# A change to a kernel

A Trainium2 kernel in raw Bass. Each change is traced through the code before it is run; then its result is given, and at the end why.

## The inputs

From the reference program:

~~~python
D_MODEL = 1024
BATCH = 1
SEQ = 256
DEPTH = 2
GRID_W = 64
Q_BLOCK = 128
EPS = 1e-6
MIN_FORGET = 1e-20
A_HEADS = 6
A_KV_HEADS = 2
A_GROUP = A_HEADS // A_KV_HEADS
A_HEAD_DIM = 64
A_AXIS_DIM = A_HEAD_DIM // 2
ROPE_THETA = 10000.0
A_WIDTH = A_HEADS * A_HEAD_DIM
A_KV_WIDTH = A_KV_HEADS * A_HEAD_DIM
B_HEADS = 4
B_HEAD_DIM = 48
B_V_DIM = 2 * B_HEAD_DIM
B_QK_WIDTH = B_HEADS * 2 * B_HEAD_DIM
B_WIDTH = B_HEADS * B_V_DIM
C_HEADS = 4
C_KEY_DIM = 64
C_VAL_DIM = 64
C_KEY_WIDTH = C_HEADS * C_KEY_DIM
C_VAL_WIDTH = C_HEADS * C_VAL_DIM
C_CHUNK = 16
D_MIX = A_WIDTH + B_WIDTH + C_VAL_WIDTH
IN_SPLITS = (A_WIDTH, A_KV_WIDTH, A_KV_WIDTH,
             B_QK_WIDTH, B_QK_WIDTH, B_WIDTH,
             C_KEY_WIDTH, C_KEY_WIDTH, C_KEY_WIDTH, C_VAL_WIDTH, C_VAL_WIDTH)
IN_COLS = A_WIDTH + 2 * A_KV_WIDTH + 2 * B_QK_WIDTH + B_WIDTH + 3 * C_KEY_WIDTH + 2 * C_VAL_WIDTH
D_FF = 2816
CONV_W = 3
HEAD_DIM = 64
D_MIX_2 = D_MODEL
D_FF_2 = 2752
NEG_INF = -1e30
def setup_inputs(seed=0):
    out = dict(first_inputs(seed))
    for name, value in second_inputs(seed + 1).items():
        if name != "x":
            out[name + "_2"] = value
    return out
def setup_inputs(seed=0):
    import zlib
    import numpy as np
    out = dict(_drawn_inputs(seed))
    spreads = {}
    factors = {'a_q_norm': 8.0,
     'a_k_norm': 8.0,
     'b_q_norm': 4.32,
     'b_k_norm': 4.499,
     'b_sub_norm': 4.035,
     'c_lb_logits': 3.246,
     'c_out_norm': 6.294,
     'conv_b': 3.641,
     'ev_conv_b_2': 4.69,
     'ev_ln_g_2': 3.803,
     'ev_ln_b_2': 22.419,
     'ev_q_norm_g_2': 8.0,
     'ev_k_norm_g_2': 8.0,
     'ev_sinks_2': 200.0,
     'od_q_norm_g_2': 8.0,
     'od_k_norm_g_2': 8.0,
     'od_pool_scale_2': 9.214}
    for name, (base, spread) in spreads.items():
        noise = np.random.default_rng([zlib.crc32(name.encode()), seed]).standard_normal(out[name].shape)
        drawn = base * np.exp(spread * noise) if base else spread * noise
        out[name] = __import__('jax').numpy.asarray(drawn.astype(out[name].dtype))
    for name, factor in factors.items():
        out[name] = (out[name] * factor).astype(out[name].dtype)
    return out
~~~

## The kernel

This version passes the check below. Parts that the changes do not touch are left out, as marked.

~~~python
import math
import numpy as np
P = 128
D = 1024
SEQ = 256
DC = D // P
FC = 22
KD = FC // 2
RING = 4
EPS = 1e-6
PHASES = [("mix1", 0), ("ffn1", 0), ("mix1", 1), ("ffn1", 1), ("ffn2", 0), ("even", 0),
          ("ffn2", 1), ("ffn2", 2), ("odd", 0), ("ffn2", 3)]
# ... lines 13 to 16 left out
PRM = {}
# ... lines 18 to 27 left out
C_ID, C_PERM, C_ONE, C_BLK, C_COS, C_SIN, C_INV = 0, 128, 256, 384, 512, 768, 1024
# ... lines 29 to 32 left out
def shape_constants():
# ... lines 34 to 40 left out
    row, col = t // 64, t % 64
# ... lines 42 to 64 left out
    def __init__(self, rows, d, bias, v, vw, chunk, base, cnt=None, sink=None, h=0):
        self.rows, self.d, self.bias, self.v, self.vw = rows, d, bias, v, vw
        self.chunk, self.base, self.cnt, self.sink, self.h = chunk, base, cnt, sink, h
def build_program(nc, xin, wa, wb, prm_d, row_d, const_d, bias_d, mask_d, pw_d, out):
# ... lines 69 to 86 left out
    with ctx:
# ... lines 88 to 98 left out
        mh, ml = mx[:, 0, :], mx[:, 1, :]
# ... lines 100 to 106 left out
        acc = sb("acc", [P, SEQ])
        rstd = sb("rstd", [P, SEQ])
# ... lines 109 to 128 left out
        gb = [ctx.enter_context(nc.psum_tensor(f"gb{n}", [P, 512], f32)) for n in range(4)]
        mb = [ctx.enter_context(nc.psum_tensor(f"mb{n}", [P, 512], f32)) for n in range(4)]
# ... lines 131 to 140 left out
        ones = con[:, C_ONE:C_ONE + P]
        def yc(c, n=1):
            return y[:, c * SEQ:(c + n) * SEQ]
        def pair(ap):
            return ap.rearrange("p (a b) -> p a b", a=2)
        def mc(buf, c, n=1):
            return buf[:, c * SEQ:(c + n) * SEQ]
        def every_other(c):
            return view(y[:, c * SEQ:c * SEQ + 1], [[2 * SEQ, 4], [1, SEQ]])
        def col(name, n=0):
            return prm[:, PRM[name] + n:PRM[name] + n + 1]
# ... lines 152 to 166 left out
        s_gu, s_guh, s_gul = sem("hidden_ready"), sem("hidden_hi_ready"), sem("hidden_lo_ready")
        s_acc, s_ss, s_lg = sem("squares_summed"), sem("x_sum_ready"), sem("x_log_ready")
        s_hh, s_hl, s_rs = sem("h_hi_ready"), sem("h_lo_ready"), sem("rstd_ready")
        s_tab, s_gs, s_up = sem("tables_loaded"), sem("gate_normed"), sem("act_scaled")
        s_gl, s_gadd, s_vl, s_vadd = sem("gate_low_copied"), sem("gate_added"), sem("value_low_copied"), sem("value_added")
        s_dch, s_pch = sem("vector_step"), sem("gpsimd_step")
        s_eps, s_ini, s_inie = sem("eps_set"), sem("start_values"), sem("start_exps")
        NAMES = ("qk_squared qk_sums qk_log qk_rsd qk_normed v_transposed v_tokens scores maxima exps "
# ... lines 175 to 181 stand in the diff
            kind, l = PHASES[n]
            return {"mix1": ("n1", 8 * l), "ffn1": ("nf", 8 * l), "even": ("n2", 8), "odd": ("n2", 32),
                    "ffn2": ("n2", 8 * (0, 2, 3, 5)[l % 4])}[kind]
        def qk_groups(kind, l):
            if kind == "mix1":
                return ([(0, [("aq", l), ("aq", l)], 64), (2, [("aq", l), ("ak", l)], 64)] +
                        [(M1_B + 2 * h, [("bq", l), ("bk", l)], 48) for h in range(4)])
            if kind == "even":
                return [(9, [("ek", 0), ("eq", 0)], 64), (11, [("eq", 0), ("eq", 0)], 64), (13, [("eq", 0)], 64)]
            return [(4 + 2 * c, [("oq", 0), ("ok", 0)], 64) for c in range(4)]
        V_GROUPS = {"mix1": [(M1_AV, 1, 0), (M1_CG, 2, 768), (M1_CV, 2, 512), (M1_BV, 2, 128), (M1_BV + 2, 1, 384)],
                    "even": [(8, 1, 0)], "odd": [(0, 2, 0), (2, 2, 256)]}
        def heads(kind):
# ... lines 195 to 199 left out
            if kind == "even":
# ... lines 201 to 207 left out
        W = {"mix1": [(1, "sqr", 0), (2, "sum", 0), (2, "norm", 0), (3, "sqr", 1), (4, "sum", 1), (4, "norm", 1),
                      (5, "rotate", 0), (5, "rope", 0), (6, "turn", 0), (7, "rotate", 1), (7, "rope", 1),
                      (9, "attn", 0), (10, "attn", 1), (11, "attn", 2), (12, "attn", 3), (13, "attn", 4), (13, "gates", 0),
                      (14, "attn", 5), (16, "level", 0), (17, "turn", 1), (17, "level", 1), (18, "turn", 2),
                      (18, "level", 2), (19, "level", 3), (19, "turn", 3), (20, "level", 4), (20, "turn", 4), (20, "sqr", 2),
                      (21, "level", 5), (21, "sum", 2), (21, "norm", 2), (22, "level", 6), (22, "sqr", 3), (23, "level", 7),
                      (23, "sum", 3), (23, "attn", 6), (23, "norm", 3), (24, "level", 8), (24, "sqr", 4), (25, "sum", 4),
                      (25, "norm", 4), (25, "attn", 7), (25, "sqr", 5), (26, "cout", 0), (26, "sum", 5), (26, "norm", 5)] +
                     [(26, "attn", t) for t in range(8, 14)] + [(26, "post", 0)],
             "even": [(1, "sig", 0), (1, "diag", 0), (2, "conv", 0), (2, "diag", 1), (3, "sig", 1), (3, "operand", 0),
                      (3, "conv", 1), (3, "diag", 2), (4, "conv", 2), (4, "diag", 3), (5, "sig", 2), (5, "taps", 0),
                      (5, "conv", 3), (6, "taps", 1), (6, "conv", 8), (7, "sig", 3), (7, "taps", 2), (7, "operand", 1),
                      (7, "conv", 9), (8, "taps", 3), (8, "conv", 10), (8, "diag", 4), (9, "turn", 0), (9, "convolved", 0),
# ... lines 221 to 228 stand in the diff
                     (13, "attn", 5), (14, "attn", 6), (14, "pool", 0), (15, "attn", 7), (15, "pool", 1), (16, "attn", 8),
                     (16, "pool", 2), (16, "attn", 9), (16, "pool", 3), (16, "attn", 10), (16, "attn", 11)]}
        def outputs(kind, what, t):
# ... lines 232 to 238 stand in the diff
                if (w, k) == (what, t):
                    return n
                n += outputs(kind, w, k)
        BIASED = {k: [hd.bias is not None for hd in heads(k) for _ in hd.rows] for k in W}
        MISC = mb[2]
        INIT_STEP = 5
        def bank_of(kind, u):
            if kind == "even":
# ... lines 247 to 307 left out
        def _(pool):
            steps = [0]
            def link(ins):
                steps[0] += 1
                ins.then_inc(s_pch, 1)
                pool.wait_ge(s_pch, steps[0])
# ... lines 314 to 328 left out
            def square(m, n, g, group):
# ... lines 330 to 334 left out
                nc.gpsimd.tensor_tensor(sq[:, 0:w], yc(c, len(gains)), yc(c, len(gains)), ALU.mult).then_inc(m["qk_squared"], 1)
# ... lines 336 to 358 left out
            def pool_chunk(m, c, n):
# ... lines 360 to 372 left out
                nc.gpsimd.tensor_tensor(p, p, yc(12 + c), ALU.subtract).then_inc(m["pooled"], 1)
            for n, (kind, l) in enumerate(PHASES):
# ... lines 375 to 384 left out
                else:
                    F, G = F0[n], G0[n]
                    pool.wait_ge(s_rs, n + 1)
                    with pool.Fori(0, FC // 2) as it:
                        for j in range(2):
# ... lines 390 to 393 left out
                            nc.gpsimd.tensor_tensor(tap[:, j, :], tap[:, j, :], rstd[:, :], ALU.mult).then_inc(s_up, 1)
                            part = ds(it * (2 * SEQ) + j * SEQ, SEQ)
                            pool.wait_ge(s_guh, it * 2 + (F + j + 1))
                            nc.gpsimd.tensor_tensor(gul[:, part], gu[:, j, :], guh[:, part].bitcast(f32),
                                                    ALU.subtract).then_inc(s_gul, 1)
        @block.scalar
        def _(act):
            def split(i, slot, nt, loaded):
                act.wait_ge(s_raw[slot], loaded)
                if not isinstance(i, int) or i >= RING:
                    act.wait_ge(s_pe, i - (RING - 1))
                nc.scalar.activation(wh[:, slot, 0:nt * P], raw[:, slot, 0:nt * P], ACT.Copy).then_inc(s_hi, 1)
# ... lines 406 to 408 left out
            def gain_hi(n, c):
                if n < NPH:
# ... lines 411 to 418 left out
                    nc.scalar.activation(hh[:, part], x[:, part], ACT.Copy, scale=prm[:, at0]).then_inc(s_hh, 1)
            def norm(n):
                act.wait_ge(s_ss, n + 1)
                nc.scalar.activation(rstd[:, :], MISC[:, 0:SEQ], ACT.Ln, bias=eps[:, 0:1], scale=1.0 / D).then_inc(s_lg, 1)
                act.wait_ge(s_lg, n + 1)
                nc.scalar.activation(rstd[:, :], rstd[:, :], ACT.Exp, scale=-0.5).then_inc(s_rs, 1)
# ... lines 425 to 457 left out
            def attention(m, kind, hs, t):
                if 3 <= t < len(hs) + 3:
# ... lines 460 to 463 left out
                    nc.scalar.activation(ptb[:, j % 2, :], mb[2][:, :], ACT.Copy).then_inc(m["probsT"], 1)
                if t < len(hs):
                    softmax_exp(m, hs, t)
                if 4 <= t < len(hs) + 4:
                    j = t - 4
                    h = hs[j]
                    if h.chunk is None:
                        act.wait_ge(m["attn_out"], j + 1)
                        nc.scalar.activation(tmo[:, :, 96 * h.h:96 * (h.h + 1)], pair(mb[3][:, :])[:, :, 0:96],
                                             ACT.Copy).then_inc(m["attn_copied"], 1)
                    elif j % 2 == 1:
                        act.wait_ge(m["attn_out"], j + 1)
                        half = (j // 2) % 2
                        nc.scalar.activation(mc(mh, h.chunk), mb[3][:, half * SEQ:(half + 1) * SEQ],
                                             ACT.Copy).then_inc(m["mix_hi"], 1)
            def do(what, g, m, n, kind, l):
                if what == "sum":
# ... lines 481 to 483 left out
                    nc.scalar.activation(sq[:, 0:w], MISC[:, 0:w], ACT.Ln, bias=eps[:, 0:1], scale=1.0 / d).then_inc(m["qk_log"], 1)
                    act.wait_ge(m["qk_log"], g + 1)
                    nc.scalar.activation(sq[:, 0:w], sq[:, 0:w], ACT.Exp, scale=-0.5).then_inc(m["qk_rsd"], 1)
                elif what == "turn":
                    _, w, at0 = V_GROUPS[kind][g]
                    act.wait_ge(m["v_transposed"], g + 1)
                    nc.scalar.activation(tv[:, :, at0:at0 + w * P], pair(MISC[:, :])[:, :, 0:w * P], ACT.Copy).then_inc(m["v_tokens"], 1)
                elif what == "attn":
                    attention(m, kind, heads(kind), g)
                elif what == "gates":
                    act.wait_ge(s_y, Y0[n] + M1_CG + 2)
                    nc.scalar.activation(atf[:, 0:8 * SEQ], yc(M1_CQ, 8), ACT.Sigmoid).then_inc(m["gate_sigs"], 1)
                elif what == "level":
                    if g == 0:
                        pack_keys(m, 1)
                        act.wait_ge(m["level_scores"], 1)
                        for b in range(2):
                            nc.scalar.activation(square_blocks(b), level_bank(gb[2 + b]), ACT.Copy).then_inc(m["diag_copied"], 1)
                    elif g < NL:
                        pack_keys(m, g + 1)
                    elif g == NL + 1:
                        act.wait_ge(m["level_scores"], NL + 2)
                        for b in range(2):
                            nc.scalar.activation(cross_blocks(b), level_bank(gb[2 + b]), ACT.Copy).then_inc(m["diag_copied"], 1)
                elif what == "cout":
                    act.wait_ge(m["mix_psum"], 1)
                    nc.scalar.activation(tmo[:, :, 384:640], pair(gb[2][:, :]), ACT.Copy).then_inc(m["c_copied"], 1)
                elif what == "post":
                    act.wait_ge(m["stats"], 1)
                    nc.scalar.activation(small[:, 64:80], small[:, 48:64], ACT.Ln, bias=eps[:, 0:1]).then_inc(m["stats_log"], 1)
                    act.wait_ge(m["stats_log"], 1)
                    nc.scalar.activation(small[:, 64:80], small[:, 64:80], ACT.Exp, scale=-0.5).then_inc(m["stats_rsd"], 1)
                    for k, (c, w) in enumerate([(3, 2), (5, 2), (7, 1)]):
                        act.wait_ge(m["mix_psum"], k + 2)
                        nc.scalar.activation(mc(mh, c, w), gb[(0, 1, 3)[k]][:, 0:w * SEQ], ACT.Copy).then_inc(m["mix_hi"], 1)
                elif what == "sig":
                    act.wait_ge(s_y, Y0[n] + 2 * g + 2)
                    nc.scalar.activation(yc(2 * g + 1), yc(2 * g + 1), ACT.Sigmoid).then_inc(m["sigmoids"], 1)
                elif what == "diag":
                    if g >= 4:
                        act.wait_ge(m["taps_multiplied"], g - 3)
                    for k in taps_of(g % 4):
                        last = nc.scalar.activation(dg[:, k, :], ident, ACT.Copy, scale=col("ecw", 31 * (2 * (g // 4) + 1) + k))
                    last.then_inc(m["diagonals"], 1)
                elif what == "convolved":
# ... lines 529 to 544 stand in the diff
            def mixer(n, kind, l):
                m, nin = M[n], IN_UNITS[kind]
                for u in range(nin + 1):
                    if u < nin:
                        split_next(U0[n] + u + RING)
                    if n == 0 and u == INIT_STEP:
                        act.wait_ge(s_ini, 1)
                        nc.scalar.activation(par[:, 8:16], par[:, 0:8], ACT.Exp).then_inc(s_inie, 1)
# ... lines 553 to 557 left out
            def feed_forward(n, kind, l):
                F, C, U, conv = F0[n], G0[n], U0[n], kind == "ffn1"
                def up(it, j, last):
                    p, i = it * 2 + (F + j), it * 4 + (U + 2 * j)
                    def ahead(k):
                        if last:
                            split_next(i + k + RING)
                        else:
                            b = U + 2 * j + k + RING
                            split(it * 4 + b, b % RING, DC, it * 16 + 16 * (b // RING + 1))
                    if not isinstance(p, int) or p >= 2:
                        act.wait_ge(s_gu, p - 1)
                    if not conv:
                        act.wait_ge(s_pe, i + 1)
                        nc.scalar.activation(low[:, j, 0, :], gb[2 * j][:, SEQ:2 * SEQ], ACT.Copy).then_inc(s_gl, 1)
                        ahead(0)
                    act.wait_ge(s_gs, p + 1)
                    gate = gs[:, j, 1:SEQ + 1]
                    if conv:
                        nc.scalar.activation(tap[:, j, :], gate, ACT.Identity,
                                             bias=prm[:, ds(it * 2 + (PRM["cb"] + l * FC + j), 1)],
                                             scale=prm[:, ds(it * 2 + (PRM["cw"] + (3 * l + 1) * FC + j), 1)]).then_inc(s_tap, 1)
                    else:
                        nc.scalar.activation(tap[:, j, :], gate, ACT.Silu).then_inc(s_tap, 1)
# ... lines 582 to 586 left out
                    nc.scalar.activation(low[:, j, 1, :], gb[2 * j + 1][:, SEQ:2 * SEQ], ACT.Copy).then_inc(s_vl, 1)
                    ahead(1)
                    act.wait_ge(s_gu, p + 1)
                    nc.scalar.activation(guh[:, ds(it * (2 * SEQ) + j * SEQ, SEQ)], gu[:, j, :], ACT.Copy).then_inc(s_guh, 1)
# ... lines 591 to 597 left out
                def down(it, j, last):
                    b = U + 2 * FC + 2 * j + RING
                    for k in range(2):
# ... lines 601 to 604 left out
                        else:
                            split(it * 4 + (b + k), (b + k) % RING, KD, it * 16 + 16 * ((b + k) // RING + 1))
# ... lines 607 to 624 left out
            for c in range(DC):
                nc.scalar.activation(mc(atf, c), mc(x, c), ACT.Square).then_inc(s_sqx, 1)
# ... lines 627 to 635 left out
        def _(dve):
            steps = [0]
            def link(ins):
                steps[0] += 1
                ins.then_inc(s_dch, 1)
                dve.wait_ge(s_dch, steps[0])
# ... lines 642 to 645 left out
            def split(i, slot, nt):
                dve.wait_ge(s_hi, i + 1)
                nc.vector.tensor_tensor(wl[:, slot, 0:nt * P], raw[:, slot, 0:nt * P], wh[:, slot, 0:nt * P].bitcast(f32),
                                        ALU.subtract).then_inc(s_lo, 1)
# ... lines 650 to 652 left out
            def gain_lo(n, c):
                if n < NPH:
# ... lines 655 to 661 left out
                    nc.vector.scalar_tensor_tensor(out=hl[:, part], in0=x[:, part], scalar=prm[:, at0],
                                                   in1=hh[:, part].bitcast(f32), op0=ALU.mult, op1=ALU.subtract).then_inc(s_hl, 1)
            def start_values():
# ... lines 665 to 677 left out
                link(nc.vector.tensor_tensor(par[:, 16:18], par[:, 8:10], par[:, 10:12], ALU.add))
# ... lines 679 to 681 left out
                link(nc.vector.tensor_tensor(par[:, 4:6], par[:, 0:2], par[:, 2:4], ALU.add))
                link(nc.vector.tensor_tensor(par[:, 20:22], par[:, 0:2], par[:, 0:2], ALU.subtract))
                link(nc.vector.tensor_tensor(par[:, 22:24], par[:, 4:6], par[:, 0:2], ALU.subtract))
                link(nc.vector.tensor_scalar(par[:, 20:24], par[:, 20:24], 0.0, None, ALU.max))
                link(nc.vector.tensor_scalar(par[:, 24:28], par[:, 20:24], -1.0, 1.0, ALU.mult, ALU.add))
                for l in range(2):
                    lam0 = 0.8 - 0.6 * math.exp(-0.3 * l)
                    link(nc.vector.tensor_tensor(par[:, 28 + l:29 + l], par[:, 13 + 2 * l:14 + 2 * l],
                                                 par[:, 12 + 2 * l:13 + 2 * l], ALU.subtract))
                    link(nc.vector.tensor_scalar(par[:, 28 + l:29 + l], par[:, 28 + l:29 + l], lam0, None, ALU.subtract))
            def norm(n):
                dve.wait_ge(s_rs, n + 1)
            def head_norm(m, g, kind, l):
                c, gains, _ = qk_groups(kind, l)[g]
                dve.wait_ge(m["qk_rsd"], g + 1)
                for k, (name, at0) in enumerate(gains):
                    ins = nc.vector.scalar_tensor_tensor(out=yc(c + k), in0=yc(c + k), scalar=col(name, at0),
                                                         in1=sq[:, k * SEQ:(k + 1) * SEQ], op0=ALU.mult, op1=ALU.mult)
                ins.then_inc(m["qk_normed"], 1)
            def rope(m, g):
                def both(at0):
                    return view(con[:, at0:at0 + 1], [[0, 2], [1, SEQ]])
                yv, tmp = pair(yc(2 * g, 2)), pair(ptb[:, 0, :])
                dve.wait_ge(m["rotated"], g + 1)
                nc.vector.tensor_tensor(tmp, pair(MISC[:, :]), both(C_SIN), ALU.mult)
                link(nc.vector.tensor_tensor(yv, yv, both(C_COS), ALU.mult))
                nc.vector.tensor_tensor(yv, yv, tmp, ALU.add).then_inc(m["roped"], 1)
            def gates(m, l):
                e = atf[:, 0:8 * SEQ]
                dve.wait_ge(m["gate_sigs"], 1)
                nc.vector.tensor_tensor(yc(M1_CQ, 2), yc(M1_CQ, 2), e[:, 0:2 * SEQ], ALU.mult)
                nc.vector.tensor_tensor(yc(M1_CG, 2), yc(M1_CG, 2), e[:, 6 * SEQ:8 * SEQ], ALU.mult)
                t0 = tt[0]
                for hp in range(2):
                    lb, rest = par[:, 20 + 2 * l + hp:21 + 2 * l + hp], par[:, 24 + 2 * l + hp:25 + 2 * l + hp]
                    for slot, src in ((0, 4 + hp), (1, 2 + hp), (2, 4 + hp)):
                        last = nc.vector.tensor_scalar(t0[:, 3 * hp + slot, :], e[:, src * SEQ:(src + 1) * SEQ], rest, lb,
                                                       ALU.mult, ALU.add)
                link(last)
                link(nc.vector.tensor_scalar(t0[:, :, :], t0[:, :, :], 1e-20, None, ALU.max))
                for hp in range(2):
                    nc.vector.tensor_scalar(kk[:, hp, :, :], t0[:, 3 * hp + 1:3 * hp + 3, :], -1.0, 1.0, ALU.mult, ALU.add)
                    last = nc.vector.tensor_tensor(qq[:, hp, :, :], t0[:, 3 * hp:3 * hp + 2, :],
                                                   view(yc(M1_CQ + hp)[:, 0:1], [[0, 2], [1, SEQ]]), ALU.mult)
                last.then_inc(m["gates_ready"], 1)
            def convolve(m, c, part):
                taps = PRM["ecw"] + 31 * c
                val, gate = yc(2 * c), yc(2 * c + 1)
                if part == 0:
                    dve.wait_ge(m["sigmoids"], c + 1)
                    if c == 0:
                        nc.vector.memset(qqf[:, 0:30], 0.0)
                    link(nc.vector.tensor_tensor(qqf[:, 30:30 + SEQ], val, gate, ALU.mult))
                    nc.vector.tensor_scalar(val, qqf[:, 0:SEQ], prm[:, taps:taps + 1], col("ecb", c), ALU.mult, ALU.add)
                    link(nc.vector.tensor_scalar(gate, qqf[:, 1:1 + SEQ], prm[:, taps + 1:taps + 2], None, ALU.mult))
                for k in range(max(2, 8 * part), min(31, 8 * part + 8)):
                    s = (val, gate)[k % 2]
                    link_second(nc.vector.scalar_tensor_tensor(out=s, in0=qqf[:, k:k + SEQ], scalar=prm[:, taps + k:taps + k + 1],
# ... lines 740 to 780 stand in the diff
                    r = row0(hs, t) + k
                    o = 2 * (r % 4)
                    dve.wait_ge(m["scores"], r + 1)
                    s, scale = mb[r % 2][:, :], h.d ** -0.5
                    if h.bias is not None:
                        if r >= 6:
                            dve.wait_ge(m["probs_turned"], row_owner(hs, r - 6) + 1)
                        link(nc.vector.scalar_tensor_tensor(out=pr[:, r % 6, :], in0=tab[:, 0:512], scalar=h.bias,
                                                            in1=s, op0=ALU.mult, op1=ALU.add))
# ... lines 790 to 796 left out
            def normalise(m, hs, t, l):
# ... lines 798 to 805 left out
                if h.sink is not None:
                    link(nc.vector.tensor_tensor(sums, sums, small[:, 24 + o:26 + o], ALU.add))
# ... lines 808 to 814 left out
                for qt in range(2):
                    p1 = pr[:, r % 6, qt * SEQ:(qt + 1) * SEQ]
                    if nr == 2:
                        last = nc.vector.scalar_tensor_tensor(out=p1, in0=p1, scalar=small[:, 80 + o + qt:81 + o + qt],
                                                              in1=pr[:, (r + 1) % 6, qt * SEQ:(qt + 1) * SEQ], op0=ALU.mult, op1=ALU.add)
# ... lines 820 to 838 left out
            def attention(m, kind, hs, t, l):
# ... lines 840 to 843 left out
                if outputs(kind, "attn", t):
                    j = (t - 4) // 2
                    c = hs[t - 4].chunk
                    dve.wait_ge(m["mix_hi"], before(kind, "attn", t) + 1)
                    nc.vector.tensor_tensor(mc(ml, c), mb[3][:, (j % 2) * SEQ:(j % 2 + 1) * SEQ],
                                            mc(mh, c).bitcast(f32), ALU.subtract).then_inc(m["mix_lo"], 1)
            def out_norms(m, l):
# ... lines 851 to 874 left out
                nc.vector.tensor_tensor(tmo[:, :, 384:640], tmo[:, :, 384:640], tv[:, :, 768:1024], ALU.mult).then_inc(m["mix_sbuf"], 1)
                done = before("mix1", "post", 0)
                for g, (c, w) in enumerate([(3, 2), (5, 2), (7, 1)]):
                    dve.wait_ge(m["mix_hi"], done + g + 1)
                    nc.vector.tensor_tensor(mc(ml, c, w), gb[(0, 1, 3)[g]][:, 0:w * SEQ],
                                            mc(mh, c, w).bitcast(f32), ALU.subtract).then_inc(m["mix_lo"], 1)
            def do(what, g, m, n, kind, l):
                if what == "norm":
                    head_norm(m, g, kind, l)
                elif what == "rope":
                    rope(m, g)
                elif what == "gates":
                    gates(m, l)
                elif what == "conv":
                    convolve(m, g // 4, g % 4)
                elif what == "operand":
                    operand_of(m, g)
                elif what == "attn":
                    attention(m, kind, heads(kind), g, l)
                elif what == "level" and 1 <= g <= NL:
                    level(m, g)
# ... lines 896 to 902 stand in the diff
                                                   in1=mc(mh, 4 + g).bitcast(f32), op0=ALU.mult, op1=ALU.subtract).then_inc(m["mix_lo"], 1)
            def mixer(n, kind, l):
                m, nin = M[n], IN_UNITS[kind]
                dve.wait_ge(s_tab, T0[n])
                for u in range(nin + 1):
                    if u < nin:
                        dve.wait_ge(s_pe, U0[n] + u + 1)
                        nc.vector.tensor_tensor(yc(u), gb[bank_of(kind, u)][:, 0:SEQ], rstd[:, :], ALU.mult).then_inc(s_y, 1)
# ... lines 911 to 915 left out
                for o in range(DC):
# ... lines 917 to 919 left out
                    nc.vector.tensor_tensor(xc, gb[o % 4][:, 0:SEQ], xc, ALU.add).then_inc(s_xa, 1)
                    dve.wait_ge(s_xa, DC * n + o + 1)
                    nc.vector.tensor_tensor(xc, gb[o % 4][:, SEQ:2 * SEQ], xc, ALU.add).then_inc(s_xo, 1)
                    split_next(U0[n] + u + RING)
                    gain_lo(n + 1, o)
            def feed_forward(n, kind, l):
                F, C, U, conv = F0[n], G0[n], U0[n], kind == "ffn1"
                def up(it, j, last):
                    p, i = it * 2 + (F + j), it * 4 + (U + 2 * j)
                    val, t = gb[2 * j + 1], tap[:, j, :]
                    def ahead(k):
                        if last:
                            split_next(i + k + RING)
                        else:
                            b = U + 2 * j + k + RING
                            split(it * 4 + b, b % RING, DC)
                    gate = gs[:, j, 1:SEQ + 1]
                    if not conv:
                        dve.wait_ge(s_gl, it * 2 + (B0[n] + j + 1))
                        nc.vector.tensor_tensor(gate, gb[2 * j][:, 0:SEQ], low[:, j, 0, :], ALU.add).then_inc(s_gadd, 1)
                        dve.wait_ge(s_gadd, it * 2 + (B0[n] + j + 1))
                        nc.vector.tensor_tensor(gate, gate, rstd[:, :], ALU.mult).then_inc(s_gs, 1)
                        ahead(0)
                    else:
                        dve.wait_ge(s_pe, i + 1)
                        nc.vector.tensor_tensor(gate, gb[2 * j][:, 0:SEQ], rstd[:, :], ALU.mult).then_inc(s_gs, 1)
# ... lines 946 to 948 left out
                        nc.vector.scalar_tensor_tensor(out=t, in0=gs[:, j, 0:SEQ], scalar=w0, in1=t,
                                                       op0=ALU.mult, op1=ALU.add).then_inc(s_c1, 1)
                        dve.wait_ge(s_c1, it * 2 + (C + j + 1))
                        nc.vector.scalar_tensor_tensor(out=t, in0=gs[:, j, 2:SEQ + 2], scalar=w2, in1=t,
                                                       op0=ALU.mult, op1=ALU.add).then_inc(s_conv, 1)
# ... lines 954 to 957 left out
                    nc.vector.tensor_tensor(gu[:, j, :], val[:, 0:SEQ], low[:, j, 1, :], ALU.add).then_inc(s_vadd, 1)
# ... lines 959 to 962 left out
                def down(it, j, last):
# ... lines 964 to 972 left out
                    nc.vector.scalar_tensor_tensor(out=xc, in0=gb[j][:, 0:SEQ], scalar=1.0 if conv else 0.5, in1=xc,
                                                   op0=ALU.mult, op1=ALU.add).then_inc(s_xa, 1)
                    dve.wait_ge(s_xa, it * 2 + (DC * n + j + 1))
                    nc.vector.scalar_tensor_tensor(out=xc, in0=gb[j][:, SEQ:2 * SEQ], scalar=1.0 if conv else 0.5, in1=xc,
                                                   op0=ALU.mult, op1=ALU.add).then_inc(s_xo, 1)
# ... lines 978 to 1003 left out
        def _(pe):
# ... lines 1005 to 1027 left out
            def norm(n):
# ... lines 1029 to 1036 left out
                nc.tensor.matmul(MISC[:, 0:SEQ], ones, acc[:, :], start=True, stop=True).then_inc(s_ss, 1)
# ... lines 1038 to 1051 left out
            def take_misc(sem, value):
                if reader[0] is not None:
                    pe.wait_ge(*reader[0])
                reader[0] = (sem, value)
# ... lines 1056 to 1112 left out
            def attend(m, kind, hs, t):
# ... lines 1114 to 1118 left out
                if h.chunk is None:
                    if h.h == 0:
                        pe.wait_ge(m["mix_lo"], 3)
# ... lines 1122 to 1127 left out
                else:
                    j = t // 2
                    if j >= 1 and t % 2 == 0:
                        pe.wait_ge(m["mix_lo"], before(kind, "attn", 2 * j + 3) + 1)
# ... lines 1132 to 1135 left out
            def do(what, g, m, n, kind, l):
                if what == "sum":
                    w = len(qk_groups(kind, l)[g][1]) * SEQ
                    pe.wait_ge(m["qk_squared"], g + 1)
                    take_misc(m["qk_log"], g + 1)
                    nc.tensor.matmul(MISC[:, 0:w], con[:, C_BLK:C_BLK + P], sq[:, 0:w], start=True, stop=True).then_inc(m["qk_sums"], 1)
                elif what == "rotate":
                    pe.wait_ge(m["qk_normed"], g + 1)
                    take_misc(m["roped"], g + 1)
                    nc.tensor.matmul(MISC[:, :], con[:, C_PERM:C_PERM + P], yc(2 * g, 2), start=True, stop=True).then_inc(m["rotated"], 1)
                elif what == "turn":
# ... lines 1147 to 1150 left out
                    take_misc(m["v_tokens"], g + 1)
                    for cc in range(w):
                        for tile in range(2):
                            last = nc.tensor.transpose(MISC[:, tile * SEQ + cc * P:tile * SEQ + (cc + 1) * P],
                                                       y[:, (c + cc) * SEQ + tile * P:(c + cc) * SEQ + (tile + 1) * P], ident)
                    last.then_inc(m["v_transposed"], 1)
                elif what == "attn":
# ... lines 1158 to 1164 left out
                elif what == "level":
                    level(m, g, n)
                elif what == "cout":
# ... lines 1168 to 1176 left out
                    last.then_inc(m["mix_psum"], 1)
                elif what == "post":
                    pe.wait_ge(m["mix_sbuf"], 1)
                    pe.wait_ge(s_y, Y0[n] + IN_UNITS[kind])
                    for k, (c, w) in enumerate([(3, 2), (5, 2), (7, 1)]):
# ... lines 1182 to 1185 left out
                                                           tmo[:, tile, at0:at0 + P], ident)
                        last.then_inc(m["mix_psum"], 1)
                elif what == "taps":
                    c = g // 4
                    pe.wait_ge(m["operands"], c + 1)
                    pe.wait_ge(m["diagonals"], g + 1)
                    if g == 4:
                        pe.wait_ge(m["convolved"], 1)
# ... lines 1194 to 1205 stand in the diff
                    nc.tensor.matmul(MISC[:, 0:SEQ], poolw[:, g, :], atf[:, g * SEQ:(g + 1) * SEQ], start=True,
                                     stop=True).then_inc(m["mix_psum"], 1)
            def mixer(n, kind, l):
                m, nin = M[n], IN_UNITS[kind]
                reader[0] = (s_lg, n + 1)
                for u in range(nin + 1):
                    i = U0[n] + u
                    if u == 0:
                        first_unit(n)
                    elif u < nin:
                        if freed_by(kind, u):
                            pe.wait_ge(s_y, Y0[n] + freed_by(kind, u))
                        tiles(i, i % RING, gb[bank_of(kind, u)][:, 0:SEQ], DC, lambda k: mc(hh, k), lambda k: mc(hl, k), True, True)
                    for what, g in plan(kind, u):
                        do(what, g, m, n, kind, l)
                pe.wait_ge(m["mix_lo"], MIX_OUT[kind])
                for o in range(DC):
# ... lines 1223 to 1225 left out
                    joined(i, i % RING, gb[o % 4], DC, lambda k: view(mc(mh, k), [[DC * SEQ, 2], [1, SEQ]]),
                           lambda k: mc(mh, k), True, True)
            def feed_forward(n, kind, l):
                F, U = F0[n], U0[n]
                def up(it, j, first):
                    for k in range(2):
# ... lines 1232 to 1238 left out
                        if kind == "ffn1" and k == 0:
                            tiles(i, slot, bank[:, 0:SEQ], DC, lambda c: mc(hh, c), lambda c: mc(hl, c), True, True)
                        else:
                            joined(i, slot, bank, DC, both_h, lambda c: mc(hh, c), True, True)
# ... lines 1243 to 1247 left out
                def down(it, j, first):
                    for k in range(2):
# ... lines 1250 to 1252 left out
                        joined(it * 4 + b, b % RING, gb[j], KD,
                               lambda c: view(mc(guh, k * KD + c), [[FC * SEQ, 2], [1, SEQ]]),
                               lambda c: mc(guh, k * KD + c), k == 0, k == 1,
# ... lines 1256 to 1282 left out
def kernel(**inputs):
# ... lines 1284 to 1297 left out
    def ev_columns(w):
        val, gate, q, k, v = np.split(w, np.cumsum([512, 512, 512, 128]), axis=1)
# ... lines 1300 to 1337 left out
    const, bias, mask = shape_constants()
# ... lines 1339 to 1351 left out
~~~

## The check

Each version is built for the chip and then run in the instruction-level simulator with its race detector on. The run must end, and the outputs must be finite and agree with the reference within bounds. A version can fail by a data race, a semaphore race, a deadlock, NaN or inf, wrong values, a read of memory that it has not written, or a refusal by the build. The simulator fills memory that was never written with NaN and refuses most reads of bytes that still belong to an earlier tile. The race detector takes semaphore waits and drains, with what follows from them, as order. Queue order serves between TensorE's matmuls and transposes, except in the row-tile case below; on another engine it does not order a compute instruction's write after an earlier compute instruction's read, whatever the distance. It also counts as data races, when nothing orders them, two engines on one PSUM bank and 32-partition quadrant, reads included; two matmuls from different row tiles of one tiling mode into one bank and quadrant; and two Pool instructions in which different Q7 cores both read or both write the same 16 partitions, the cores being counted from each operand's start partition. A wait on an engine's compute instruction covers its earlier compute instructions. Most reads of SBUF or PSUM bytes last written under another tensor's name are refused, padding included.

## Change 1, to the kernel above

~~~diff
--- before.py
+++ after.py
@@ -175,7 +175,7 @@
                  "probs probs_turned probsT attn_out mix_hi mix_lo").split()
         OWN = {"mix1": ("rotated roped attn_copied mix_psum mix_sbuf gate_sigs gates_ready k_packed level_scores diag_copied level_copied totals q_up k_up stats "
                         "stats_log stats_rsd c_copied").split(),
-               "even": "mix_sbuf sigmoids diagonals operands taps_multiplied convolved ln_operand ln_sum ln_log ln_rsd ln_out ln_sig".split(), "odd": ["mix_psum", "pooled"]}
+               "even": "sigmoids diagonals operands taps_multiplied convolved ln_operand ln_sum ln_log ln_rsd ln_out ln_sig".split(), "odd": ["mix_psum", "pooled"]}
         M = {n: {w: sem(f"{k}{l}_{w}") for w in NAMES + OWN[k]}
              for n, (k, l) in enumerate(PHASES) if k in IN_UNITS}
         def norm_gain(n):
@@ -221,8 +221,10 @@
                       (9, "conv", 11), (9, "diag", 5), (10, "diag", 6), (11, "sqr", 0), (11, "diag", 7), (12, "sum", 0),
                       (12, "norm", 0), (12, "sqr", 1), (12, "taps", 4), (13, "attn", 0), (13, "sum", 1), (13, "norm", 1),
                       (13, "sqr", 2), (13, "taps", 5), (14, "attn", 1), (14, "sum", 2), (14, "norm", 2), (14, "attn", 2),
-                      (14, "taps", 6), (14, "attn", 3), (14, "attn", 4), (14, "taps", 7), (14, "attn", 5),
-                      (14, "convolved", 1)] + [(14, "attn", t) for t in range(6, 12)] + [(14, "ln", 0)],
+                      (14, "taps", 6), (14, "attn", 3), (14, "taps", 7), (14, "attn", 4), (14, "convolved", 1),
+                      (14, "attn", 5), (14, "ln", 0), (14, "ln", 1), (14, "attn", 6), (14, "ln", 2), (14, "attn", 7),
+                      (14, "attn", 8), (14, "ln", 3), (14, "attn", 9), (14, "ln", 4), (14, "attn", 10), (14, "ln", 5),
+                      (14, "attn", 11)],
              "odd": [(2, "turn", 0), (4, "turn", 1), (5, "sqr", 0), (6, "sum", 0), (6, "norm", 0), (7, "sqr", 1), (8, "sum", 1),
                      (8, "norm", 1), (8, "attn", 0), (9, "sqr", 2), (9, "attn", 1), (10, "sum", 2), (10, "norm", 2),
                      (10, "attn", 2), (11, "sqr", 3), (11, "attn", 3), (12, "sum", 3), (12, "norm", 3), (12, "attn", 4),
@@ -232,7 +234,9 @@
             if what == "attn":
                 hs = heads(kind)
                 return 1 if 4 <= t < len(hs) + 4 and hs[t - 4].chunk is not None and t % 2 == 1 else 0
-            return {"post": 3, "ln": 4, "pool": 1}.get(what, 0)
+            if what == "ln":
+                return 4 if t == 4 else 0
+            return {"post": 3, "pool": 1}.get(what, 0)
         def before(kind, what, t):
             n = 0
             for _, w, k in W[kind]:
@@ -529,16 +533,18 @@
                     c = 2 * g + 1
                     act.wait_ge(m["taps_multiplied"], 4 * g + 4)
                     nc.scalar.activation(yc(2 * c), gb[3][:, 0:SEQ], ACT.Identity, bias=col("ecb", c)).then_inc(m["convolved"], 1)
-                elif what == "ln":
+                elif what == "ln" and g == 2:
                     act.wait_ge(m["ln_sum"], 2)
                     nc.scalar.activation(rstd[:, :], MISC[:, 0:SEQ], ACT.Ln, bias=eps[:, 0:1], scale=1.0 / 512).then_inc(m["ln_log"], 1)
                     act.wait_ge(m["ln_log"], 1)
                     nc.scalar.activation(rstd[:, :], rstd[:, :], ACT.Exp, scale=-0.5).then_inc(m["ln_rsd"], 1)
-                    act.wait_ge(m["ln_out"], 1)
-                    nc.scalar.activation(every_other(1), every_other(0), ACT.Sigmoid).then_inc(m["ln_sig"], 1)
+                elif what == "ln" and g == 4:
                     for c in range(4):
-                        act.wait_ge(m["mix_sbuf"], c + 1)
-                        nc.scalar.activation(mc(mh, c), yc(2 * c), ACT.Copy).then_inc(m["mix_hi"], 1)
+                        act.wait_ge(m["ln_out"], c + 1)
+                        nc.scalar.activation(yc(2 * c + 1), yc(2 * c), ACT.Silu, bias=col("lnb", c)).then_inc(m["ln_sig"], 1)
+                    for c in range(4):
+                        act.wait_ge(m["ln_sig"], c + 1)
+                        nc.scalar.activation(mc(mh, c), yc(2 * c + 1), ACT.Copy).then_inc(m["mix_hi"], 1)
                 elif what == "pool":
                     act.wait_ge(m["mix_psum"], g + 1)
                     nc.scalar.activation(mc(mh, 4 + g), MISC[:, 0:SEQ], ACT.Copy, scale=col("ps", g)).then_inc(m["mix_hi"], 1)
@@ -740,41 +746,31 @@
                                                                in1=s, op0=ALU.mult, op1=ALU.add))
                 dve.wait_ge(s_dch, steps[0])
                 if part == 3:
-                    link(nc.vector.tensor_tensor(val, val, gate, ALU.add))
+                    nc.vector.tensor_tensor(val, val, gate, ALU.add).then_inc(m["ln_operand"], 1)
             def operand_of(m, g):
                 c = 2 * g + 1
                 dve.wait_ge(m["sigmoids"], c + 1)
                 nc.vector.memset(operand[g][:, 0:30], 0.0)
                 nc.vector.tensor_tensor(operand[g][:, 30:30 + SEQ], yc(2 * c), yc(2 * c + 1), ALU.mult).then_inc(m["operands"], 1)
-            def layer_norm(m):
-                dve.wait_ge(m["convolved"], 2)
-                link(nc.vector.tensor_tensor(acc[:, :], yc(0), yc(2), ALU.add))
-                link(nc.vector.tensor_tensor(acc[:, :], acc[:, :], yc(4), ALU.add))
-                nc.vector.tensor_tensor(acc[:, :], acc[:, :], yc(6), ALU.add).then_inc(m["ln_operand"], 1)
-                dve.wait_ge(m["ln_sum"], 1)
-                for c in range(4):
-                    last = nc.vector.scalar_tensor_tensor(out=yc(2 * c), in0=MISC[:, 0:SEQ], scalar=-1.0 / 512,
-                                                          in1=yc(2 * c), op0=ALU.mult, op1=ALU.add)
-                link(last)
-                link(nc.vector.tensor_tensor(every_other(1), every_other(0), every_other(0), ALU.mult))
-                nc.vector.tensor_tensor(yc(1), yc(1), yc(5), ALU.add)
-                link(nc.vector.tensor_tensor(yc(3), yc(3), yc(7), ALU.add))
-                nc.vector.tensor_tensor(acc[:, :], yc(1), yc(3), ALU.add).then_inc(m["ln_operand"], 1)
-                dve.wait_ge(m["ln_rsd"], 1)
-                for c in range(4):
-                    last = nc.vector.scalar_tensor_tensor(out=yc(2 * c), in0=yc(2 * c), scalar=col("lng", c), in1=rstd[:, :],
-                                                          op0=ALU.mult, op1=ALU.mult)
-                link(last)
-                for c in range(4):
-                    last = nc.vector.tensor_scalar(yc(2 * c), yc(2 * c), col("lnb", c), None, ALU.add)
-                last.then_inc(m["ln_out"], 1)
-                dve.wait_ge(m["ln_sig"], 1)
-                for c in range(4):
-                    nc.vector.tensor_tensor(yc(2 * c), yc(2 * c), yc(2 * c + 1), ALU.mult).then_inc(m["mix_sbuf"], 1)
-                done = before("even", "ln", 0)
-                for c in range(4):
-                    dve.wait_ge(m["mix_hi"], done + c + 1)
-                    nc.vector.tensor_tensor(mc(ml, c), yc(2 * c), mc(mh, c).bitcast(f32), ALU.subtract).then_inc(m["mix_lo"], 1)
+            def layer_norm(m, g):
+                if g == 1:
+                    dve.wait_ge(m["ln_sum"], 1)
+                    for c in range(4):
+                        last = nc.vector.scalar_tensor_tensor(out=yc(2 * c), in0=MISC[:, 0:SEQ], scalar=-1.0 / 512,
+                                                              in1=yc(2 * c), op0=ALU.mult, op1=ALU.add)
+                    last.then_inc(m["ln_operand"], 1)
+                    dve.wait_ge(m["ln_operand"], 3)
+                    nc.vector.tensor_tensor(every_other(1), every_other(0), every_other(0), ALU.mult).then_inc(m["ln_operand"], 1)
+                elif g == 3:
+                    dve.wait_ge(m["ln_rsd"], 1)
+                    for c in range(4):
+                        nc.vector.scalar_tensor_tensor(out=yc(2 * c), in0=yc(2 * c), scalar=col("lng", c), in1=rstd[:, :],
+                                                       op0=ALU.mult, op1=ALU.mult).then_inc(m["ln_out"], 1)
+                elif g == 5:
+                    done = before("even", "ln", 4)
+                    for c in range(4):
+                        dve.wait_ge(m["mix_hi"], done + c + 1)
+                        nc.vector.tensor_tensor(mc(ml, c), yc(2 * c + 1), mc(mh, c).bitcast(f32), ALU.subtract).then_inc(m["mix_lo"], 1)
             def row_max(m, hs, t):
                 h = hs[t]
                 for k in range(len(h.rows)):
@@ -896,7 +892,7 @@
                 elif what == "post":
                     out_norms(m, l)
                 elif what == "ln":
-                    layer_norm(m)
+                    layer_norm(m, g)
                 elif what == "pool":
                     dve.wait_ge(m["mix_hi"], before(kind, "pool", g) + 1)
                     nc.vector.scalar_tensor_tensor(out=mc(ml, 4 + g), in0=MISC[:, 0:SEQ], scalar=col("ps", g),
@@ -1194,12 +1190,19 @@
                     for k in taps_of(g % 4):
                         last = nc.tensor.matmul(gb[3][:, 0:SEQ], dg[:, k, :], operand[c][:, k:k + SEQ], start=k == 0, stop=k == 30)
                     last.then_inc(m["taps_multiplied"], 1)
-                elif what == "ln":
-                    pe.wait_ge(m["ln_operand"], 1)
-                    take_misc(m["ln_operand"], 2)
-                    nc.tensor.matmul(MISC[:, 0:SEQ], ones, acc[:, :], start=True, stop=True).then_inc(m["ln_sum"], 1)
+                elif what == "ln" and g == 0:
+                    pe.wait_ge(m["ln_operand"], 2)
+                    pe.wait_ge(m["convolved"], 2)
+                    take_misc(m["ln_operand"], 3)
+                    for c in range(4):
+                        last = nc.tensor.matmul(MISC[:, 0:SEQ], ones, yc(2 * c), start=c == 0, stop=c == 3)
+                    last.then_inc(m["ln_sum"], 1)
+                elif what == "ln" and g == 2:
+                    pe.wait_ge(m["ln_operand"], 4)
                     take_misc(m["ln_log"], 1)
-                    nc.tensor.matmul(MISC[:, 0:SEQ], ones, acc[:, :], start=True, stop=True).then_inc(m["ln_sum"], 1)
+                    for c in range(4):
+                        last = nc.tensor.matmul(MISC[:, 0:SEQ], ones, yc(2 * c + 1), start=c == 0, stop=c == 3)
+                    last.then_inc(m["ln_sum"], 1)
                 elif what == "pool":
                     pe.wait_ge(m["pooled"], g + 1)
                     take_misc(m["mix_lo"], before(kind, "pool", g) + 1)
~~~

### Trace

1. Hunks in order.
   - `mix_sbuf` leaves the `even` semaphores.
   - The `even` plan moves `taps 7` and `convolved 1` earlier, and spreads `ln 0` to `ln 5` among `attn 5` to `attn 11`.
   - `outputs` gives four for `ln` only at t == 4.
   - ACT: `ln 2` does Ln/Exp into `rstd`. `ln 4` does Silu into `yc(1,3,5,7)` and copies to `mh` 0..3.
   - DVE: the last add of `convolve` increments `ln_operand` instead of linking. `layer_norm` is split over g = 1, 3, 5, and `acc` is dropped.
   - The DVE dispatch passes `g`.
   - PE: `ln 0` and `ln 2` each accumulate four matmuls into MISC (`mb[2]`).

2. Counts of `ln_operand`. `conv 3` gives c=0, part 3, value 1. `conv 11` gives c=2, part 3, value 2. DVE `ln 1` gives 3 after its last MISC read, and 4 after the squares. PE `ln 0` waits for 2, PE `ln 2` for 4, DVE for 3. Every increment is from DVE, so no second source can meet a wait.

3. Does losing the `link` in `convolve` expose `qqf` or `val`? The line `dve.wait_ge(s_dch, steps[0])` stands before the add, so the counted tap operations are finished before it. The add reads only `yc(0)`, `yc(1)`, so the next channel's write of `qqf[:, 30:]` does not meet it. `steps` counts inside `link`, so one link fewer shifts nothing. The next DVE reader of `yc(0)` is `ln 1`, after `ln_sum` 1, which PE raises after `ln_operand` 2. Closed.

4. PE `ln 0` reads `yc(0), yc(2), yc(4), yc(6)`. 0 and 4 come from DVE (`ln_operand` 2). 2 and 6 come from ACT's `yc(2 * c)` with c = 1, 3 (`convolved` 2). All are awaited. The group is start at c=0, stop at c=3 in one bank, with nothing of PE between, so the `first_mm` clearing described in the Trainium skill's "PSUM — Partial Sum Buffer" does not hit a partial sum. The sum equals the old one over `acc`.

5. DVE `ln 1` overwrites `yc(2c)` after `ln_sum` 1, so PE's reads are over. The wait for `ln_operand` 3 comes before `every_other(1)` is written. It covers the old reads of `yc(1)`, `yc(5)` by `convolve` and of `yc(3)`, `yc(7)` by `operand_of`, and makes the four centred blocks visible to the squares. `every_other(1)` starts at SEQ with step 2*SEQ, count 4: blocks 1, 3, 5, 7, which is what PE `ln 2` reads after value 4.

6. MISC ownership: attention also uses `mb[2]` through `probsT`. The order on PE is attn 5, ln 0, attn 6, ln 2, attn 7. `ln 0` waits for the prior reader and registers `(ln_operand, 3)`. A later taker then waits until DVE has read MISC. `ln 2` registers `(ln_log, 1)`, raised by ACT's read of MISC. The take inside PE's attention stands in lines left out. A bank conflict would need that take to be missing, and the passing plan for `mix1` already mixes `turn` and `sum` on MISC with attention, for which a take is needed.

7. Could `ln 2` deadlock? PE waits for the last reader of attn 6, while ACT runs attn 6, ln 2, attn 7. If PE turned in slot 6 a head whose `probsT` copy ACT makes only in slot 7, ACT would hang on `ln_sum` 2. ACT in slot t copies j = t - 3. The existing `mix1` order has attn 5, then `turn 1`, then attn 6 much later. ACT's `turn 1` waits for `v_transposed`, behind PE's take. With a turn ahead by one slot that plan would hang, and it passes. So PE turns in the same slot, and `probsT` 4 is raised in ACT's attn 6, ahead of ln 2.

8. DVE against PE: DVE `ln 1` stands between attn 5 and attn 6 and needs PE through attn 5. In `mix1`, DVE's `norm 2` lies in the same place after attn 5 and depends on PE's `sum 2` after attn 5, so slot 5 on PE needs no DVE slot 6. ACT `convolved 1` needs `taps_multiplied` 8. PE issues taps 7 after attn 3, and diagonals 7 were issued at unit 11. No cycle.

9. `rstd`: ACT overwrites it after `ln_sum` 2, which follows `ln_operand` 4, a DVE instruction later than every `yc(u)` product that reads `rstd`. DVE `ln 3` waits for `ln_rsd` 1. Its writes to `yc(2c)` follow PE's first sums and the squares' reads through the same chain. Closed.

10. ACT `ln 4`, c=0..3: `ln_out` 1..4 guard `yc(2c)`. The write to `yc(2c+1)` follows PE's read of the squares, since ACT waited for `ln_sum` 2 in `ln 2`. Silu(n + lnb), with n already scaled by `lng` and `rstd`, equals the old (n + lnb)·sigmoid(n + lnb). The bias is a per-partition column, which "ScalarE: Activation LUTs" of the Trainium skill allows for an ACTIVATE. Silu is already used in `ffn2`. The copies wait for `ln_sig` 1..4.

11. `mix_hi` on ACT: attn 5 = 1, attn 7 = 2, attn 9 = 3, ln 4 = 4..7, attn 11 = 8. `before("even", "ln", 4)` = 3, so DVE `ln 5` waits for 4..7. `before` for attn 11 = 3 + 4 = 7, wait 8. On DVE, `mix_lo` is 1, 2, 3, then 4..7 in `ln 5`, then 8. Attn 10 produces no output between, so counting the four at ln 4 agrees with `ln 5`. PE's `attend` for j=3 waits for `before(attn 9) + 1` = 3. The total stays 8.

12. Is DVE `ln 5`'s read of `yc(2c+1)` ordered? `mix_hi` is raised by an ACT copy issued after the `ln_sig` wait, so yes. `ml` uses chunks 0..3. Attention writes its own chunks. Any aliasing of `mx` with attention scratch lies in left-out declarations, and nothing printed shows one.

13. At the end of the phase the last MISC reader is a `probsT` copy instead of `ln_log`. The `odd` plan also ends with `attn 11`, after its last `pool`, so the following norm meets a tail of the same form. No printed `even` path still uses `mix_sbuf`.

14. No fault survives. The riskiest new access is the DVE read of MISC in `ln 1` between two attention slots, closed by `take_misc(m["ln_operand"], 3)`. The residual doubt is in the unseen attention lines and buffer aliases. The forecast is that the version passes.

Verdict before the run: it passes the check (chance of passing: 86 in 100).

### Result

The version passed the check. It also gave the right result on a Trainium2 chip.

## Why change 1 passed

A near version deadlocked:

~~~text
DeadlockException: Deadlock detected!
simulate(): machine quiescent with 14 timeline(s) still parked — deadlock:
  Core 0: PE waits for DVE, DVE waits for PE.
  The program has branches, so an instruction said to be still to come may never run.
  Core 0: PE is stuck at I-11539 (Matmult, kernel.py:1106): even0_ln_operand (Sem231) is 2 and must be >= 3. DVE I-6256 (TensorScalarPtr, kernel.py:759) would add 1, but comes 12 instructions after I-6237, where DVE is stuck; 1 more instruction would add to it.
[cut]
~~~

From that version to this one:

~~~diff
--- before.py
+++ after.py
@@ -223,5 +223,5 @@
                       (13, "sqr", 2), (13, "taps", 5), (14, "attn", 1), (14, "sum", 2), (14, "norm", 2), (14, "attn", 2),
                       (14, "taps", 6), (14, "attn", 3), (14, "taps", 7), (14, "attn", 4), (14, "convolved", 1),
-                      (14, "attn", 5), (14, "ln", 0), (14, "attn", 6), (14, "ln", 1), (14, "attn", 7), (14, "ln", 2),
+                      (14, "attn", 5), (14, "ln", 0), (14, "ln", 1), (14, "attn", 6), (14, "ln", 2), (14, "attn", 7),
                       (14, "attn", 8), (14, "ln", 3), (14, "attn", 9), (14, "ln", 4), (14, "attn", 10), (14, "ln", 5),
                       (14, "attn", 11)],
~~~

The tightest place is MISC (`mb[2]`) between `attn 5` and `attn 6`. PE's `ln 0` registers `take_misc(m["ln_operand"], 3)`, so the next taker of MISC on PE must wait until DVE has read the sums. The third `ln_operand` increment comes from DVE's `ln 1`, after its four MISC reads.

In this version the plan reads `(14, "ln", 0), (14, "ln", 1), (14, "attn", 6)`. DVE reaches `ln 1` before any work of `attn 6`, and it needs only `ln_sum` 1, which PE raises in `ln 0`. PE's later take is therefore met.

The near version had `attn 6` before `ln 1`. Its message shows a PE Matmult stuck with `ln_operand` at 2, needing 3. DVE's I-6256, which would add 1, stood 12 instructions after I-6237, where DVE waited for PE. The Matmult is likely PE's use of MISC in `attn 6`, and I-6237 likely a DVE wait in the same slot; the message names neither slot. The one further instruction that adds fits the squares, value 4.

The deciding rule comes from the code and the message: the reader that frees MISC must precede, in its own queue, any work that waits on PE past the next take.

The trace in hindsight. The forecast was right. Steps 6 and 8 decided it: step 6 found that the take after `ln 0` holds PE for `ln_operand` 3, and step 8 that DVE can reach `ln 1` with PE only through `attn 5`. Step 14, however, credits `take_misc(m["ln_operand"], 3)` alone. That orders the data, but the same wait hung the near version; the place of `ln 1` before `attn 6` in the plan keeps it from hanging, and no step says so outright. Step 6's take in attention and step 7's turning slot rested on left-out lines and inference. The stuck Matmult waiting on `ln_operand` supports the first, and the pass settles that neither causes a failure in the simulator.

To carry over. When new stages sharing a PSUM bank are interleaved with a pipelined plan, check on each engine's queue that the instruction freeing the bank comes before any work that waits for what PE issues after its next take of that bank.
